# A change to a kernel

A Trainium2 kernel in raw Bass. Each change is traced through the code before it is run; then its result is given, and at the end why.

## The inputs

From the reference program:

~~~python
D_MODEL = 1024
BATCH = 1
SEQ = 256
DEPTH = 1
CHUNK = 64
D_SSM = D_MODEL // 2
SSM_GROUP = 16
N_GROUPS = D_SSM // SSM_GROUP
STATE = 64
N_HEADS = 8
HEAD_DIM = 64
D_ATTN = N_HEADS * HEAD_DIM
D_IN = D_SSM + 3 * D_ATTN
D_FF = 4 * D_MODEL
Q_BLOCK = 128
EPS = 1e-6
DT_MIN = 1e-3
DT_MAX = 1e-1
DEPTH_2 = 2
MLA_HEADS = 8
MLA_NOPE = 64
MLA_ROPE = 32
MLA_V = 64
MLA_Q_RANK = 256
MLA_KV_RANK = 128
NSA_HEADS = 8
NSA_KV_HEADS = 2
NSA_HPG = NSA_HEADS // NSA_KV_HEADS
NSA_HD = 64
NSA_ROT = NSA_HD // 4
L_CMP = 32
S_CMP = 16
CMP_HIDDEN = 128
L_SLC = 64
N_SEL = 16
WINDOW = 512
ROPE_THETA = 500000.0
D_FF_2 = 2816
ALPHA = (2 * DEPTH_2) ** 0.25
BETA = (8 * DEPTH_2) ** -0.25
LN_EPS = 1e-5
RMS_EPS = 1e-6
NEG = -1e30
BIG = 1e30
SPLITS = (MLA_Q_RANK, MLA_KV_RANK, MLA_ROPE, NSA_HEADS * NSA_HD, 6 * NSA_KV_HEADS * NSA_HD, 3 * NSA_HEADS, D_MODEL, D_MODEL)
D_IN_2 = sum(SPLITS)
_drawn_inputs = setup_inputs
def setup_inputs(seed=0):
    out = dict(first_inputs(seed))
    for name, value in second_inputs(seed + 1).items():
        if name != "x":
            out[name + "_2"] = value
    return out
def setup_inputs(seed=0):
    import zlib
    import numpy as np
    out = dict(_drawn_inputs(seed))
    spreads = {}
    factors = {'norm_mix': 5.144,
     'A_re': 64.0,
     'A_im': 3.159,
     'log_dt': 3.368,
     'B_re': 4.492,
     'B_im': 4.495,
     'C_re': 4.512,
     'C_im': 4.514,
     'b_glu': 8.0,
     'b_gate': 8.0,
     'norm_mlp': 3.25,
     'norm_final': 2.691,
     'q_norm_g_2': 8.0,
     'kv_norm_g_2': 8.0,
     'cmp_pe_k_2': 8.0,
     'cmp_k_w1_2': 3.432,
     'cmp_k_b1_2': 37.444,
     'cmp_k_w2_2': 3.366,
     'cmp_pe_v_2': 6.732,
     'cmp_v_b1_2': 8.0}
    for name, (base, spread) in spreads.items():
        noise = np.random.default_rng([zlib.crc32(name.encode()), seed]).standard_normal(out[name].shape)
        drawn = base * np.exp(spread * noise) if base else spread * noise
        out[name] = __import__('jax').numpy.asarray(drawn.astype(out[name].dtype))
    for name, factor in factors.items():
        out[name] = (out[name] * factor).astype(out[name].dtype)
    return out
~~~

## The kernel

This version passes the check below. Parts that the changes do not touch are left out, as marked.

~~~python
from contextlib import ExitStack
import numpy as np
import concourse.bass as bass
from concourse import mybir
F32 = mybir.dt.float32
F32R = mybir.dt.float32r
BF16 = mybir.dt.bfloat16
ALU = mybir.AluOpType
ACT = mybir.ActivationFunctionType
AX = mybir.AxisListType
P = 128
T = 256
NTT = T // P
D = 1024
KD = D // P
DS = 512
KS = DS // P
HEADS = 8
# ... lines 19 to 25 left out
SLAB = 2048
WCOLS = SLAB // KD
# ... lines 28 to 33 left out
Q_RANK, KV_RANK, ROPE_M = 256, 128, 32
# ... lines 35 to 63 left out
SLABS1 = FF1 // (2 * P)
SLABS2 = FF2 // (2 * P)
# ... lines 66 to 87 left out
def plan():
    slabs, used, last = [], [0, 0, 0], [1, 2]
    def oldest():
        return 3 - sum(last)
    def add(what, part, slot=None):
# ... lines 93 to 98 left out
    where = {}
    def mark(name):
        where[name] = len(slabs)
# ... lines 102 to 161 left out
def hybrid_ssm_attention_kernel(nc, a, out):
    slabs, where = plan()
    for n, (_, _, slot, _u) in enumerate(slabs):
# ... lines 165 to 168 left out
    for what, part, slot, _u in slabs:
        total[slot] += num_loads(what, part)
        loads_so_far.append(total[slot])
    with ExitStack() as ctx:
# ... lines 173 to 176 left out
        banks = ctx.enter_context(nc.psum_tensor("bank", [P, 8, 512], F32))
        bank = [banks[:, i, :] for i in range(8)]
        raw = sb("raw", [P, 3, SLAB])
        wh = sb("wh", [P, 3, SLAB], F32R)
        wl = sb("wl", [P, 3, SLAB], F32R)
# ... lines 182 to 185 left out
        uh, ul = u_parts[:, :, 0, :], u_parts[:, :, 1, :]
        bh = sb("bh", [P, KD, T], F32R)
        bl = sb("bl", [P, KD, T], F32R)
# ... lines 189 to 192 left out
        act_out = sb("act_out", [P, 2, T])
        hid = sb("hid", [P, 2, T])
# ... lines 195 to 208 left out
        earlier = sb("earlier", [P, P], BF16)
# ... lines 210 to 226 left out
        used = [sem(f"used{i}") for i in range(3)]
        dve_chain, act_chain, pool_chain = sem("dve_chain"), sem("act_chain"), sem("pool_chain")
        dve_n, act_n, pool_n = [0], [0], [0]
# ... lines 230 to 240 left out
        norm_out = sem("norm_out")
# ... lines 242 to 256 left out
        gate_half, gate_sum = sem("gate_half"), sem("gate_sum")
        up_half_out, up_sum = sem("up_half_out"), sem("up_sum")
        hid_ready = sem("hid_ready")
        tile_done, tile_half = sem("tile_done"), sem("tile_half")
        hid_step = sem("hid_step")
        hid_turned, relu_done = sem("hid_turned"), sem("relu_done")
        lin_free = [sem("lin_free0"), sem("lin_free1")]
        def two(b):
            return b[:, :].rearrange("p (a t) -> p a t", a=2)
        def chain(eng, count, s, ins):
            count[0] += 1
            ins.then_inc(s, 1)
            eng.wait_ge(s, count[0])
        def slab_view(buf, slot, kt, c):
            return buf[:, slot, 0:kt * c].rearrange("p (k c) -> p k c", c=c)
# ... lines 272 to 275 left out
        def slab_loads(what, part, slot):
# ... lines 277 to 299 left out
            if what == "in2":
# ... lines 301 to 303 left out
                if i == 1:
                    n1, n2 = KV_RANK + ROPE_M, 3 * HEADS
# ... lines 306 to 335 left out
        def sp_slab(sp, n, part=None, more=0):
            what, p0, slot, u = slabs[n]
            part = p0 if part is None else part
            if not (isinstance(more, int) and u + more == 0):
                sp.wait_ge(split[slot], more + u)
# ... lines 341 to 350 left out
        def act_round(act, n, more=0):
            what, part, slot, u = slabs[n]
            act.wait_ge(raw_full[slot], more * 16 + 16 * loads_so_far[n])
            if not (isinstance(more, int) and u + more == 0):
                act.wait_ge(used[slot], more + u)
            for src, dst in zip(slab_pieces(raw, n, False), slab_pieces(wh, n, True)):
                ins = act.copy(dst, src)
            ins.then_inc(rounded[slot], 1)
        def dve_split(dve, n, more=0):
            what, part, slot, u = slabs[n]
            dve.wait_ge(rounded[slot], more + u + 1)
            for src, upper, dst in zip(slab_pieces(raw, n, False), slab_pieces(wh, n, True), slab_pieces(wl, n, True)):
                ins = dve.tensor_tensor(dst, src, upper.bitcast(F32), ALU.subtract)
            ins.then_inc(split[slot], 1)
        def act_round_half(act, n, j):
            _w, _p, slot, u = slabs[n]
            if j == 0:
                act.wait_ge(raw_full[slot], 16 * loads_so_far[n])
                act.wait_ge(used[slot], u)
            c = slice(j * SLAB // 2, (j + 1) * SLAB // 2)
            ins = act.copy(wh[:, slot, c], raw[:, slot, c])
            if j == 1:
                ins.then_inc(rounded[slot], 1)
        def dve_split_quarter(dve, n, j):
            _w, _p, slot, u = slabs[n]
# ... lines 376 to 379 left out
            ins = dve.tensor_tensor(wl[:, slot, c], raw[:, slot, c], wh[:, slot, c].bitcast(F32), ALU.subtract)
            if j == 3:
                ins.then_inc(split[slot], 1)
        def pe_slab(pe, n, more=0):
            slot, u = slabs[n][2:]
            pe.wait_ge(split[slot], more + u + 1)
            return slot
        def mm3(pe, o, wa, wb, xa, xb, start, stop, swap=False):
            for n, (w, x) in enumerate(((wa, xa), (wa, xb), (wb, xa))):
                if swap:
                    w, x = x, w
                mm = pe.matmul(o, w, x, start=start and n == 0, stop=stop and n == 2, skip_group_check=True)
            return mm
# ... lines 393 to 398 left out
        def rows_part(pe, slot, b0, xh, xl, k0, tt, half):
            t = slice(tt * P, (tt + 1) * P)
            for k in range(2):
                mm = mm3(pe, two(bank[b0 + 2 * tt + half]), xh[:, k0 + k, t], xl[:, k0 + k, t],
                         feats(slab_view(wh, slot, 2, D)[:, k, :], half), feats(slab_view(wl, slot, 2, D)[:, k, :], half), False, False)
            return mm
        def rows_pe(pe, slot, b0, xh, xl, k0, j):
# ... lines 406 to 409 left out
            mm.then_inc(used[slot], 1)
        def rows_two(pe, b0, j, wait_a, wait_b):
# ... lines 412 to 419 left out
            mm.then_inc(used[slot_a], 1)
# ... lines 421 to 423 left out
            rows_part(pe, slot_b, b0, *b, 1, 1).then_inc(used[slot_b], 1)
        def ffn_pe(pe, n0, iters, has_up, ih0, j):
            per = 3 if has_up else 2
            net = net_index(j)
            def up_half(n, more, b, by_tile=False, turn=None):
                slot = pe_slab(pe, n, more)
                def upper(f, k):
                    return pe.matmul(two(bank[b + f]), slab_view(wh, slot, KD, WCOLS)[:, k, f * P:(f + 1) * P],
                                     u_parts[:, k, :, :], start=k == 0, stop=False, skip_group_check=True)
                def lower(f, k):
                    return pe.matmul(bank[b + f][:, 0:T], slab_view(wl, slot, KD, WCOLS)[:, k, f * P:(f + 1) * P], uh[:, k, :],
                                     start=False, stop=k == KD - 1, skip_group_check=True)
                for f in range(2):
                    for k in range(KD):
                        upper(f, k)
                    for k in range(KD):
                        mm = lower(f, k)
                    if by_tile and f == 0:
                        mm.then_inc(tile_done, 1)
                    if turn is not None and f == 0:
                        turn_product(turn)
                mm.then_inc(used[slot], 1)
            def turn_product(b):
                pe.wait_ge(hid_step, 2 * ih0 + 1)
                for f in range(2):
                    for tt in range(NTT):
# ... lines 450 to 459 stand in the diff
                rows_pe(pe, slot, 0, hh, hl, 0, j)
            def last_hidden(n, i, xh, xl):
                slot = pe_slab(pe, n)
                pe.wait_ge(hid_ready, i + ih0 + 1)
# ... lines 464 to 473 stand in the diff
                pe.wait_ge(res_copy_act, 4)
                gate(n1, b=6, turn=5)
            down(n1 + 1, 0)
            if has_up:
                up_half(n1 + 2, 0, 6)
            with pe.Fori(2, iters - 1, 1) as i:
                gate(n1, i - 1, i)
                down(n1 + 1, i - 1, i - 1)
# ... lines 482 to 489 stand in the diff
        def ffn_split(eng, do, n0, iters, has_up, epilogue, opening, then=None):
# ... lines 491 to 498 stand in the diff
            def turn(i, more, at):
                step(at, "gate", i, more)
                step(at + 1, "down", i - 1, more)
                if has_up:
                    step(at + 2, "up", i, more)
            opening()
            with eng.Fori(2, iters - 2, 1) as i:
                turn(i, i - 1, n1)
            turn(iters - 2, 0, n1 + per * (iters - 3))
            last = n1 + per * (iters - 2)
            do(eng, last + 2)
            epilogue("gate", last, iters - 1, 0)
            if last + 3 < len(slabs):
                do(eng, last + 3)
            if then is not None:
                then("gate", iters - 1)
            if has_up:
                epilogue("up", last + 1, iters - 1, 0)
                if last + 4 < len(slabs):
                    do(eng, last + 4)
            epilogue("down", last + per - 1, iters - 2, 0)
            epilogue("down", last + per, iters - 1, 0)
        def net_index(j):
            return 0 if j == 2 else gated_net(j) + 1
        def gated_net(j):
            return 2 * ((j - 3) // 3) + (j - 3) % 3 // 2
        gate_z, up_z = gates[:, 0:2, :], gates[:, 2:4, :]
        def halves(b):
            return [banks[:, b:b + 2, h * T:(h + 1) * T] for h in range(2)]
        def seed(act, j, b0, scale, tt):
            if b0 == 4:
                act.wait_ge(bank_zero, (j - 1) // 3 + 1)
            else:
                act.wait_ge(norm_out, parts_count(j - 1, 1, 1))
            if j == 2:
                act.wait_ge(res_copy_act, 4)
            for half in range(2):
                ins = act.activation(two(bank[b0 + 2 * tt + half]), feats(res_tok[:, tt, :], half), ACT.Copy, scale=scale)
            ins.then_inc(seeded, 1)
        def ffn_act_engine(act, n0, iters, has_up, ih0, j, scale):
            net = net_index(j)
            def epilogue(what, n, i, more):
                if what == "down":
# ... lines 542 to 551 stand in the diff
                    act.copy(up_z, halves(6)[1]).then_inc(up_half_out, 1)
                    return
                if not (isinstance(i, int) and i == 0):
                    act.wait_ge(hid_ready, i + ih0)
                b = 6 if isinstance(i, int) and i == 1 and not has_up else 4
                act.copy(gate_z, halves(b)[1]).then_inc(gate_half, 1)
            def silu(what, i):
                if what == "gate" and has_up:
                    act.wait_ge(gate_sum, i + (ih0 - net))
                    act.activation(act_out[:, :, :], gate_z, ACT.Silu).then_inc(ffn_act, 1)
            def first_step(n, function, s):
                wait_used(act, n)
                act.activation(act_out[:, :, :], two(bank[4]), function).then_inc(s, 1)
            def round_product(b):
                act.wait_ge(hid_turned, net + 1)
                act.copy(hh[:, :, :], two(bank[b])).then_inc(hid_step, 1)
            def opening_gated():
# ... lines 569 to 574 left out
                epilogue("gate", n0 + 2, 1, 0)
                seed(act, j, 0, scale, 1)
                silu("gate", 1)
# ... lines 578 to 580 left out
            def opening_plain():
                act_round(act, n0 + 2)
                first_step(n0, ACT.Relu, relu_done)
                for tt in range(NTT):
                    seed(act, j, 0, scale, tt)
                round_product(5)
                epilogue("gate", n0 + 1, 1, 0)
                act_round(act, n0 + 3)
                act_round(act, n0 + 4)
            ffn_split(act, act_round, n0, iters, has_up, epilogue, opening_gated if has_up else opening_plain, then=silu)
# ... lines 591 to 596 stand in the diff
                    dve.tensor_tensor(gate_z, gate_z, halves(b)[0], ALU.add).then_inc(gate_sum, 1)
                    if has_up or not (isinstance(i, int) and i == iters - 1):
                        return
                if has_up and what == "down":
                    return
                if not has_up and what == "down":
                    i = i + 1
                    if isinstance(i, int) and i >= iters - 1:
                        return
# ... lines 606 to 612 stand in the diff
                    dve.tensor_tensor(bl[:, 0, :], hid[:, 0, :], bh[:, 0, :].bitcast(F32), ALU.subtract)
                    dve.wait_ge(up_half_out, i + (ih0 - SLABS1 + 1 - net))
                    dve.tensor_tensor(up_z[:, 1, :], up_z[:, 1, :], bank[7][:, 0:T], ALU.add).then_inc(up_sum, 1)
                    dve.wait_ge(up_sum, i + (ih0 - SLABS1 + 1 - net))
                    dve.tensor_tensor(hid[:, 1, :], act_out[:, 1, :], up_z[:, 1, :], ALU.mult).then_inc(hid_step, 1)
                    dve.wait_ge(hid_step, 2 * i + (2 * ih0 + 1))
                    dve.tensor_copy(bh[:, 1, :], hid[:, 1, :]).then_inc(hid_step, 1)
                    dve.wait_ge(hid_step, 2 * i + (2 * ih0 + 2))
                    dve.tensor_tensor(bl[:, 1, :], hid[:, 1, :], bh[:, 1, :].bitcast(F32), ALU.subtract).then_inc(hid_ready, 1)
                    return
                if has_up:
                    dve.wait_ge(up_half_out, i + (ih0 - SLABS1 + 1 - net))
                    dve.tensor_tensor(up_z, up_z, halves(6)[0], ALU.add).then_inc(up_sum, 1)
                    dve.wait_ge(up_sum, i + (ih0 - SLABS1 + 1 - net))
                    dve.wait_ge(ffn_act, i + (ih0 - SLABS1 + 1))
                    dve.tensor_tensor(hid[:, :, :], act_out[:, :, :], up_z, ALU.mult).then_inc(hid_step, 1)
                else:
                    if what == "down":
                        slot, u = slabs[n][2:]
                        dve.wait_ge(used[slot], more + u + 1)
                    dve.wait_ge(gate_sum, i + (ih0 - net))
                    dve.scalar_tensor_tensor(out=hid[:, :, :], in0=gate_z, scalar=0.0, in1=gate_z,
                                             op0=ALU.max, op1=ALU.mult).then_inc(hid_step, 1)
                dve.wait_ge(hid_step, 2 * i + (2 * ih0 + 1))
                last = isinstance(i, int) and i == iters - 1
                xh, xl = (bh[:, 0:2, :], bl[:, 0:2, :]) if last else (hh[:, :, :], hl[:, :, :])
                dve.tensor_copy(xh, hid[:, :, :]).then_inc(hid_step, 1)
                dve.wait_ge(hid_step, 2 * i + (2 * ih0 + 2))
                dve.tensor_tensor(xl, hid[:, :, :], xh.bitcast(F32), ALU.subtract).then_inc(hid_ready, 1)
            def lower_product(b):
                dve.wait_ge(hid_step, 2 * ih0 + 2)
                dve.tensor_tensor(hl[:, :, :], two(bank[b]), hh[:, :, :].bitcast(F32), ALU.subtract).then_inc(hid_ready, 1)
            def opening_gated():
                dve_split(dve, n0 + 3)
# ... lines 647 to 653 stand in the diff
                dve_split(dve, n0 + 5)
                epilogue("up", n0 + 4, 1, 0)
                dve_split(dve, n0 + 6)
            def opening_plain():
                dve.wait_ge(relu_done, 1)
                dve.tensor_tensor(hid[:, :, :], act_out[:, :, :], act_out[:, :, :], ALU.mult).then_inc(hid_step, 1)
                dve_split(dve, n0 + 2)
                lower_product(5)
                epilogue("gate", n0 + 1, 1, 0)
# ... lines 663 to 665 left out
            ffn_split(dve, dve_split, n0, iters, has_up, epilogue, opening_gated if has_up else opening_plain)
        BIG = ["mix1", "mlp1", "final1"] + [(w, l) for l in range(LAYERS) for w in ("fa", "mix", "fb")]
        BIG = {name: j for j, name in enumerate(BIG)}
# ... lines 669 to 684 left out
        LAST_SLAB = [None, where["out1"] + 3, where["ffn1"] + 2 * SLABS1 - 1]
        for l in range(LAYERS):
            LAST_SLAB += [where[("fa", l)] + 3 * SLABS2 - 1, where[("out2", l)] + 3, where[("fb", l)] + 3 * SLABS2 - 1]
        def out_count(j, tt, half):
            return 4 * (j - 1) + 2 * tt + half + 1
        def parts_count(j, tt, half):
            return KD + out_count(j, tt, half)
# ... lines 692 to 699 left out
        def big_act(act, j, next_round, eps):
            def round_half(tt):
                c = slice(tt * P, (tt + 1) * P)
                for half in range(2):
                    act.wait_ge(turned, 2 + out_count(j, tt, half))
                    act.copy(uh[:, 4 * half:4 * half + 4, c],
                             bank[2 * tt + half].rearrange("p (k t) -> p k t", k=4)).then_inc(norm_h, 1)
            act.activation(affine[:, 0, 1:2], quarter[:, 1:2], ACT.Sqrt)
            for tt in range(NTT):
# ... lines 709 to 713 left out
                if j == 1:
                    for half in range(2):
                        act.wait_ge(tok_out, out_count(j, tt, half))
                        act.copy(res_tok[:, tt, half * 512:(half + 1) * 512], z_sums(j, tt, half)).then_inc(res_copy_act, 1)
# ... lines 718 to 726 left out
        def big_stats(dve, j, rms, tt):
            link = lambda ins: chain(dve, dve_n, dve_chain, ins)
            link(half_stats(dve, j, tt, 1))
            ins = dve.bn_aggr(moments[:, tt, :], bn6[:, tt, :, :])
            if rms:
# ... lines 732 to 735 left out
        def big_out(dve, j, rms, tt):
            link = lambda ins: chain(dve, dve_n, dve_chain, ins)
            if not rms:
                dve.wait_ge(tok_stats, 2 * j + tt + 1)
            for half in range(2):
                c = slice(half * 512, (half + 1) * 512)
                if not rms:
                    link(dve.scalar_tensor_tensor(out=y_tok[:, tt, c], in0=z_sums(j, tt, half), scalar=moments[:, tt, 0:1],
                                                  in1=gain_t[:, c], op0=ALU.subtract, op1=ALU.mult))
# ... lines 745 to 747 left out
                if rms:
# ... lines 749 to 751 left out
                    ins = dve.scalar_tensor_tensor(out=res_tok[:, tt, c], in0=y_tok[:, tt, c], scalar=affine[:, tt, 0:1],
                                                   in1=bias_t[:, c], op0=ALU.mult, op1=ALU.add)
                ins.then_inc(tok_out, 1)
        def big_lower(dve, j, tt):
            c = slice(tt * P, (tt + 1) * P)
            for half in range(2):
                k = slice(4 * half, 4 * half + 4)
# ... lines 759 to 765 stand in the diff
                big_stats(dve, j, rms, tt)
                big_out(dve, j, rms, tt)
# ... lines 768 to 774 stand in the diff
                v = scaled_tile(k)
                chain(dve, dve_n, dve_chain, dve.tensor_copy(uh[:, k, :], v))
                dve.tensor_tensor(ul[:, k, :], v, uh[:, k, :].bitcast(F32), ALU.subtract).then_inc(norm_out, 1)
        def gain_loads(sp, j):
            g, b = {1: ("norm_mlp", None), 2: ("norm_final", None)}.get(j, ({3: "ln_f1", 4: "ln_mix", 5: "ln_f2"}[3 + j % 3],) * 2)
            if b is None:
                src = a[g] if j == 2 else a[g][0]
                sp.dma_start(gain_t, src.rearrange("(o d) -> o d", o=1).to_broadcast([P, D])).then_inc(gain_in, 16)
# ... lines 783 to 802 left out
        def norm_act(act, idx, tb, kt, scale, y, o_h, meanwhile=None):
            act.wait_ge(var_done, idx + 1)
            act.activation(rstd[:, :], bank[6][:, T:2 * T], ACT.Sqrt, scale=scale, bias=quarter[:, 1:2]).then_inc(root_done, 1)
            if meanwhile is not None:
                meanwhile()
            for k in range(kt):
                act.wait_ge(scaled, tb + k + 1)
                act.copy(o_h(k), y(k)).then_inc(small_h, 1)
        def norm_dve(dve, idx, tb, kt, gain, y, o_h, o_l):
            dve.wait_ge(root_done, idx + 1)
            chain(dve, dve_n, dve_chain, dve.reciprocal(rstd[:, :], rstd[:, :]))
            for k in range(kt + 2):
# ... lines 815 to 817 left out
                if k >= 2:
                    dve.wait_ge(small_h, tb + k - 1)
                    dve.tensor_tensor(o_l(k - 2), y(k - 2), o_h(k - 2).bitcast(F32), ALU.subtract).then_inc(small_out, 1)
# ... lines 821 to 824 left out
        tile_u = lambda k: uh[:, k, :]
        tile_l = lambda k: ul[:, k, :]
# ... lines 827 to 832 left out
        rows_in = flat(act_out)
# ... lines 834 to 837 left out
        c_nat = [flat(hid).rearrange("p (i a s) -> p i a s", i=4, a=2), flat(stat).rearrange("p (i a s) -> p i a s", i=4, a=2)]
# ... lines 839 to 864 left out
        def used_by(n):
            return slabs[n][2], slabs[n][3] + 1
        def wait_used(eng, n):
            slot, c = used_by(n)
            eng.wait_ge(used[slot], c)
        def lin_pe(pe, n, b, ready=None, kt=KD, c=WCOLS, tiles=2, xa=tile_u, xb=tile_l, inc=True):
            slot = pe_slab(pe, n)
            order = [(f, k) for f in range(tiles) for k in range(kt)]
            if ready is not None:
                order.sort(key=lambda x: x[1])
            for f, k in order:
                if ready is not None and f == 0:
                    ready(k)
                mm = mm3(pe, bank[b + f // 2][:, (f % 2) * T:(f % 2 + 1) * T],
                         slab_view(wh, slot, kt, c)[:, k, f * P:(f + 1) * P],
                         slab_view(wl, slot, kt, c)[:, k, f * P:(f + 1) * P],
                         xa(k), xb(k), k == 0 and (f % 2 == 0 or ready is None), k == kt - 1)
# ... lines 882 to 900 stand in the diff
                f, k = divmod(q, KD)
                mm = mm3(pe, bank[b][:, f * T:(f + 1) * T],
                         slab_view(wh, slot, KD, WCOLS)[:, k, f * P:(f + 1) * P],
                         slab_view(wl, slot, KD, WCOLS)[:, k, f * P:(f + 1) * P],
                         uh[:, k, :], ul[:, k, :], q == 0, k == KD - 1)
            if j == 3:
                mm.then_inc(used[slot], 1)
        def lin_tokens(pe, n, b, c0, width, c, kt=KD, at=0, xa=uh, xb=ul):
            slot = slabs[n][2]
            for tt in range(NTT):
                for k in range(kt):
                    mm = mm3(pe, bank[b][:, at + tt * width:at + (tt + 1) * width],
                             xa[:, k, tt * P:(tt + 1) * P], xb[:, k, tt * P:(tt + 1) * P],
                             slab_view(wh, slot, kt, c)[:, k, c0:c0 + width],
                             slab_view(wl, slot, kt, c)[:, k, c0:c0 + width], k == 0, k == kt - 1)
            return mm
        N_IN1, N_GATE1, N_GLU, N_UP1, N_OUT1, N_FFN1 = (where[w] for w in ("in1", "gate1", "glu", "up1", "out1", "ffn1"))
# ... lines 918 to 937 left out
        def b1_sp(sp):
            for tt in range(NTT):
                sp.dma_start(res_tok[:, tt, :], a["x"][0].rearrange("(a p) d -> p a d", p=P)[:, tt, :]).then_inc(x_in[tt], 16)
            for n in range(N_FFN1):
# ... lines 942 to 954 left out
            n0 = N_FFN1
# ... lines 956 to 959 left out
            with sp.Fori(1, SLABS1, 1) as i:
# ... lines 961 to 964 left out
            sp_slab(sp, n0 + 2 * SLABS1 - 1)
        def pool_consts(pool):
            def link(ins):
                chain(pool, pool_n, pool_chain, ins)
# ... lines 969 to 1003 left out
        def start_vectors(eng, names):
            for name in names:
# ... lines 1006 to 1011 left out
                eng.dma_start(rows_in[r0:r0 + src.shape[0], 0:P], src).then_inc(vec_in, 16)
# ... lines 1013 to 1054 left out
        def b1_dve_params(dve):
# ... lines 1056 to 1063 left out
            dve.tensor_tensor(col(FRAC), col(TURNS), col(WHOLE), ALU.subtract).then_inc(prep_dve, 1)
# ... lines 1065 to 1139 left out
        def dve_phase(dve, i):
# ... lines 1141 to 1143 left out
            dve.tensor_tensor(s, s, c, ALU.subtract).then_inc(ph_ready, 1)
# ... lines 1145 to 1176 left out
        def dve_state(dve, s):
# ... lines 1178 to 1187 left out
            dve.tensor_tensor(hid[:, :, :], two(bank[s % 2]), sin2, ALU.mult).then_inc(bu_free, 1)
# ... lines 1189 to 1198 left out
            dve.tensor_tensor(p[:, 2:4, :], act_out[:, :, :], sin2, ALU.mult).then_inc(prod_done, 1)
# ... lines 1200 to 1255 left out
        def act_o(act, j):
            act.wait_ge(av_done, 2 * j + 2)
            act.copy(bh[:, KS + j, :], bank[6][:, 0:T]).then_inc(o_half, 1)
        def dve_o(dve, j):
            dve.wait_ge(o_half, j + 1)
            dve.tensor_tensor(bl[:, KS + j, :], bank[6][:, 0:T], bh[:, KS + j, :].bitcast(F32), ALU.subtract).then_inc(o_taken, 1)
        def pe_slab1(pe, g, half=None):
# ... lines 1263 to 1268 left out
            if g == 0:
                lin_pe(pe, n, b, lambda k: pe.wait_ge(norm_out, k + 1))
# ... lines 1271 to 1279 left out
            if half != 0:
                mm.then_inc(used[slot], 1)
# ... lines 1282 to 1401 left out
        def act_up(act, n0, r, q):
            p = q // 2
            if q % 2:
                for f in range(2):
                    k = 4 * p + 2 * f
                    act.wait_ge(merged_sum, 4 * r + 2 * p + f + 1)
                    act.copy(uh[:, k:k + 2, :], merged[:, k:k + 2, :]).then_inc(merged_h, 1)
# ... lines 1409 to 1415 left out
        def dve_merge(dve, r, p, read):
# ... lines 1417 to 1420 left out
            for f, k in enumerate(two_tiles):
                dve.wait_ge(merged_h, 4 * r + 2 * p + f + 1)
                dve.tensor_tensor(ul[:, k, :], merged[:, k, :], uh[:, k, :].bitcast(F32), ALU.subtract).then_inc(merged_l, 1)
# ... lines 1424 to 1428 left out
        def act_evict(act, g):
            wait_used(act, N_IN1 + g)
            b = bank[4 + g % 2]
            if g < 2:
                act.copy(us[:, 2 * g:2 * g + 2, :], two(b)).then_inc(lin_free[g % 2], 1)
            elif g < 8:
                o = (qT[:, 2 * (g - 2):2 * (g - 2) + 2, :] if g < 4 else kT[:, 2 * (g - 4):2 * (g - 4) + 2, :] if g < 6
                     else v_tok[:, :, (g - 6) * WCOLS:(g - 5) * WCOLS])
                act.activation(o, two(b), ACT.Copy, scale=SCALE_N if g < 4 else 1.0).then_inc(lin_free[g % 2], 1)
# ... lines 1438 to 1442 left out
        def b1_act(act):
# ... lines 1444 to 1457 left out
            for half in range(2):
                c = slice(half * SLAB // 2, (half + 1) * SLAB // 2)
                act.copy(wh[:, 0, c], raw[:, 0, c]).then_inc((first_half, rounded[0])[half], 1)
            act.wait_ge(prep_dve, 2)
            for k in range(KD):
                act.wait_ge(turned, k // 4 + 1)
                if k >= 4:
                    act.wait_ge(norm_out, k - 3)
# ... lines 1466 to 1538 left out
            for i in range(2):
                link(act.activation(us[:, 2 * i:2 * i + 2, :], us[:, 2 * i:2 * i + 2, :], ACT.Gelu_apprx_tanh))
                act.copy(bh[:, 2 * i:2 * i + 2, :], us[:, 2 * i:2 * i + 2, :]).then_inc(gelu_h, 1)
# ... lines 1542 to 1549 left out
            for i in range(2):
                act.wait_ge(glu_y, i + 1)
                act.copy(bh[:, 2 * i:2 * i + 2, :], us[:, 2 * i:2 * i + 2, :]).then_inc(glu_h, 1)
# ... lines 1553 to 1562 left out
            ffn_act_engine(act, N_FFN1, SLABS1, False, 0, 2, 0.5)
            big_act(act, 2, N_FFN1 + 2 * SLABS1 + 1, 1)
        def b1_dve(dve):
            link = lambda ins: chain(dve, dve_n, dve_chain, ins)
# ... lines 1567 to 1569 left out
            dve.tensor_tensor(wl[:, 0, c], raw[:, 0, c], wh[:, 0, c].bitcast(F32), ALU.subtract).then_inc(split[0], 1)
# ... lines 1571 to 1621 left out
            for i in range(2):
                dve.wait_ge(gelu_h, i + 1)
                dve.tensor_tensor(bl[:, 2 * i:2 * i + 2, :], us[:, 2 * i:2 * i + 2, :], bh[:, 2 * i:2 * i + 2, :].bitcast(F32),
                                  ALU.subtract).then_inc(gelu_l, 1)
# ... lines 1626 to 1634 left out
            for i in range(2):
                dve.wait_ge(glu_h, i + 1)
                dve.tensor_tensor(bl[:, 2 * i:2 * i + 2, :], us[:, 2 * i:2 * i + 2, :], bh[:, 2 * i:2 * i + 2, :].bitcast(F32),
                                  ALU.subtract).then_inc(glu_l, 1)
# ... lines 1639 to 1641 left out
            dve_gate(dve, N_UP1 + 3, 2, "A", 0, gated)
            dve_merge(dve, 0, 0, 3)
            dve_split(dve, N_OUT1 + 1)
            dve_gate(dve, N_UP1 + 4, 0, "A", 1, gated)
            dve_merge(dve, 0, 1, 4)
            for q in range(4):
                if q < 3:
# ... lines 1649 to 1655 stand in the diff
        kc, vc, ks, kw = (shared[:, 1024 + i * T:1024 + (i + 1) * T] for i in range(4))
        ksw = shared[:, 1024 + 2 * T:1024 + 4 * T].rearrange("p (a t) -> p a t", a=2)
        vsw = shared[:, 2048:2560].rearrange("p (w a d) -> p a w d", w=2, a=NTT)
        vs, vw = (shared[:, 2048 + i * T:2048 + (i + 1) * T].rearrange("p (a d) -> p a d", a=NTT) for i in range(2))
        vm = shared[:, 2560:3584].rearrange("p (a d) -> p a d", a=NTT)
        qm, km = sq, tmp
        cq = small[:, 0:512].rearrange("p (k t) -> p k t", k=2)
# ... lines 1663 to 1675 left out
        probs = [flat(hid)[:, 0:ATT], flat(act_out)[:, 0:ATT], late[:, 0:ATT], late[:, ATT:2 * ATT]]
        probs_t = [flat(stat)[:, 0:ATT], small[:, 768:768 + ATT], late[:, 2 * ATT:3 * ATT], late[:, 3 * ATT:4 * ATT]]
        p_cmp_t = small[0:N_CMP, 1344:3392]
        x_f = [flat(act_out)[:, 0:480], flat(hid)[:, 0:480]]
        x_halves = [[flat(t_)[:, 512 * i:512 * i + 480] for t_ in (bh, bl)] for i in range(2)]
# ... lines 1681 to 1703 left out
        def b2_ffn_sp(sp, l, tag):
# ... lines 1705 to 1707 left out
            with sp.Fori(1, SLABS2 - 1, 1) as i:
# ... lines 1709 to 1714 left out
            for n in range(3 * SLABS2 - 4, 3 * SLABS2):
                sp_slab(sp, n0 + n)
        def b2_sp(sp, l):
# ... lines 1718 to 1721 left out
            for n in range(where[("in2", l)], where[("fb", l)]):
                if n == where[("out2", l)]:
# ... lines 1724 to 1726 left out
            b2_ffn_sp(sp, l, "fb")
# ... lines 1728 to 1758 left out
        def pe_values(pe, l, p):
            pair = [unit(p, e) for e in range(2)]
            w = pair[0][4]
            first = w is None or w == 1
# ... lines 1763 to 1777 left out
                for e in range(2):
                    h = pair[e][3]
                    pe.matmul(o[e][:, 0:T], vcc[:, e * HD:(e + 1) * HD], p_cmp_t[:, h * T:(h + 1) * T], start=False, stop=True,
                              skip_group_check=True).then_inc(o_done, 1)
        def out_group(p):
            return p if p < HEADS // 2 else HEADS // 2 + (p - HEADS // 2) // 2
        def b2_pe(pe, l):
# ... lines 1785 to 1791 stand in the diff
                if i == 1:
                    pe.wait_ge(v_read, l + 1)
                elif i == 2:
                    pe.wait_ge(norm_in, norms[("q", l)][1] + 2)
                elif i >= 3:
                    pe.wait_ge(lin2[i % 2], 8 * l + (i - 1) // 2)
                slot = slabs[n][2]
                if i != 1:
                    lin_pe(pe, n, b)
                else:
                    pe_slab(pe, n)
                    c = KV_RANK + ROPE_M + 3 * HEADS
                    for k in range(KD):
                        mm3(pe, bank[b][:, 0:T], slab_view(wh, slot, KD, c)[:, k, 0:P], slab_view(wl, slot, KD, c)[:, k, 0:P],
                            uh[:, k, :], ul[:, k, :], k == 0, k == KD - 1)
                    for k in range(KD):
                        mm = mm3(pe, bank[b][0:56, T:2 * T], slab_view(wh, slot, KD, c)[:, k, P:c],
                                 slab_view(wl, slot, KD, c)[:, k, P:c], uh[:, k, :], ul[:, k, :], k == 0, k == KD - 1)
                    mm.then_inc(used[slot], 1)
# ... lines 1811 to 1825 left out
            slot = pe_slab(pe, n)
            for k in range(2):
                pe.wait_ge(small_out, qt + k + 1)
            for h in range(HEADS):
                for k in range(2):
                    mm = mm3(pe, bank[h // 2][0:QK_M, (h % 2) * T:(h % 2 + 1) * T],
                             slab_view(wh, slot, 2, HEADS * QK_M)[:, k, h * QK_M:(h + 1) * QK_M],
                             slab_view(wl, slot, 2, HEADS * QK_M)[:, k, h * QK_M:(h + 1) * QK_M],
                             hh[:, k, :], hl[:, k, :], k == 0, k == 1)
            mm.then_inc(used[slot], 1)
            pe_perm(pe, l, 3)
            pe.wait_ge(small_out, vt + 1)
            def cmp_hidden(i):
                n = where[("cmp", l)] + i
                slot = pe_slab(pe, n)
                pe.wait_ge(x_l, 2 * l + i + 1)
                xh, xl = (t_.rearrange("p (s c) -> p s c", s=16) for t_ in x_halves[i])
                for k in range(16):
                    mm = mm3(pe, bank[6 + i][0:2 * N_CMP, 0:P], slab_view(wh, slot, 16, P)[:, k, :], slab_view(wl, slot, 16, P)[:, k, :],
                             xh[:, k, :], xl[:, k, :], k == 0, k == 15, swap=True)
                mm.then_inc(used[slot], 1)
# ... lines 1847 to 1858 left out
            slot = pe_slab(pe, n)
            wk = lambda w_: slab_view(w_, slot, 1, 2 * HEADS * HD)[:, 0, :].rearrange("p (h c) -> p h c", h=HEADS)
            for tt in range(NTT):
                pe.wait_ge(lin2[tt], 8 * l + 3)
                c = slice(tt * P, (tt + 1) * P)
                mm = mm3(pe, bank[4 + tt][:, :], ckh[:, c], ckl[:, c], wk(wh)[:, :, HD:], wk(wl)[:, :, HD:], True, True)
            mm.then_inc(tok_done, 1)
            cmp_turn(1)
            for h in range(HEADS):
                if h % 2 == 0:
                    pe.wait_ge(m_sined, 4 * l + h // 2 + 1)
                mm = mm3(pe, bank[h // 2][0:HD, (h % 2) * T:(h % 2 + 1) * T], wk(wh)[:, h, 0:HD], wk(wl)[:, h, 0:HD], ckh[:, :], ckl[:, :],
                         True, True)
            mm.then_inc(used[slot], 1)
# ... lines 1873 to 1944 left out
        def act_turned(act, l, p, e):
# ... lines 1946 to 1949 left out
            act.copy(probs_t[2 * (p % 2) + e], bank[2 + e][:, 0:ATT]).then_inc(t_taken, 1)
# ... lines 1951 to 1963 left out
        def act_gates(act, l, i):
            wait_used(act, where[("gate2", l)] + i)
            act.activation(gates[:, 2 * i:2 * i + 2, :], two(bank[4 + i % 2]), ACT.Tanh, scale=0.5).then_inc(lin2[i % 2], 1)
        def b2_act(act, l):
            link = lambda ins: chain(act, act_n, act_chain, ins)
            nj = BIG[("fa", l)]
# ... lines 1970 to 1974 left out
            act.copy(vsw, bank[5].rearrange("p (a w d) -> p a w d", a=NTT, w=2)).then_inc(v_read, 1)
            for i in range(6):
# ... lines 1977 to 1985 left out
                if i == 0:
                    act.copy(cq, two(b)).then_inc(norm_in, 2)
                    idx, tb = norms[("q", l)]
                    norm_squares(act, tb, 2, lambda k: cq[:, k, :])
                elif i == 1:
                    act.copy(ckv, b[:, 0:T]).then_inc(norm_in, 1)
                    act.activation(gn_f, b[32:56, T:2 * T], ACT.Tanh, scale=0.5).then_inc(gn_in, 1)
                    act.copy(kpe, b[0:ROPE_M, T:2 * T]).then_inc(lin2[1], 1)
# ... lines 1994 to 1996 left out
                elif i in (2, 3):
                    act.activation(rope_raw[r % 2], two(b), ACT.Copy, scale=SCALE_N).then_inc(lin2[i % 2], 1)
# ... lines 1999 to 2001 left out
                elif i == 4:
                    act.copy(rope_raw[r % 2][:, 0, :], b[:, 0:T])
                    act.copy(vc, b[:, T:2 * T]).then_inc(lin2[0], 2)
                else:
                    act.copy(rope_raw[r % 2], two(b)).then_inc(lin2[1], 1)
# ... lines 2007 to 2011 left out
            act.wait_ge(tok_out, out_count(nj, 1, 1))
            for b in range(4):
                act.activation(qm[0:QK_M, 2 * b:2 * b + 2, :], two(bank[b])[0:QK_M], ACT.Copy, scale=SCALE_M).then_inc(m_read, 1)
            for i in range(2):
# ... lines 2016 to 2018 left out
                act.copy(ctok[i], bank[6 + i][0:2 * N_CMP, 0:P]).then_inc(ctok_in, 1)
            act_round(act, where[("ukv", l)] + 2)
            act.wait_ge(tok_done, l + 1)
            for tt in range(NTT):
                act.copy(vm[:, tt, :], bank[4 + tt][:, :]).then_inc(lin2[tt], 1)
# ... lines 2024 to 2028 left out
            for b in range(4):
                act.copy(km[0:HD, 2 * b:2 * b + 2, :], two(bank[b])[0:HD]).then_inc(km_k, 1)
# ... lines 2031 to 2035 left out
            for s in range(NP + 2):
# ... lines 2037 to 2046 left out
                if s >= 2 and group_ends(s - 2):
                    act.wait_ge(o_done, NU * l + 2 * (s - 1))
                    act.copy(bh[:, out_group(s - 2), :], bank[6][:, 0:T]).then_inc(o2_half, 1)
# ... lines 2050 to 2067 left out
        def dve_rope(dve, l, r):
# ... lines 2069 to 2074 left out
            dve.tensor_tensor(rope_tmp[:, 0:w, :], two(bank[7])[:, 0:w, :], bc(sin_n), ALU.mult).then_inc(bank7_free, 1)
# ... lines 2076 to 2097 left out
        def b2_dve(dve, l):
            link = lambda ins: chain(dve, dve_n, dve_chain, ins)
            TT = lambda o, x, y, op: link(dve.tensor_tensor(o, x, y, op))
            nj = BIG[("fa", l)]
            ffn_dve_engine(dve, where[("fa", l)], SLABS2, True, SLABS1 + 2 * l * SLABS2, nj)
            n0 = where[("in2", l)]
            big_dve(dve, nj, False, n0 + 1)
            dve_split(dve, n0 + 2)
            for i in range(7):
# ... lines 2107 to 2121 left out
                if i >= 5:
# ... lines 2123 to 2128 left out
                    dve.tensor_tensor(x_halves[c][1], x_f[c], x_halves[c][0].bitcast(F32), ALU.subtract).then_inc(x_l, 1)
# ... lines 2130 to 2133 left out
            for b in range(4):
                dve.wait_ge(m_perm, 4 * l + b + 1)
                dve.tensor_tensor(m_sin[r, 2 * b:2 * b + 2, :], two(bank[b])[r], bc(sin_m, r), ALU.mult).then_inc(m_sined, 1)
# ... lines 2137 to 2166 left out
            dve.tensor_tensor(s3, s3, bc3(c_sums[:, 0, :]), ALU.subtract).then_inc(cs_shift, 1)
# ... lines 2168 to 2174 left out
            for s in range(NP + 2):
# ... lines 2176 to 2187 left out
                if s >= 2 and group_ends(s - 2):
                    dve.wait_ge(o2_half, 8 * l + out_group(s - 2) + 1)
                    dve.tensor_tensor(bl[:, out_group(s - 2), :], bank[6][:, 0:T], bh[:, out_group(s - 2), :].bitcast(F32),
                                      ALU.subtract).then_inc(o2_taken, 1)
            for b in range(2):
                dve.wait_ge(lin2[b], 8 * (l + 1))
            for q in range(4):
                dve_split(dve, where[("proj", l)] + q + 2)
                dve_up(dve, where[("proj", l)], l + 1, q)
# ... lines 2197 to 2206 stand in the diff
            dve.wait_ge(gain_in, gains_loaded(J_LAST))
            for tt in range(NTT):
                half_stats(dve, J_LAST, tt, 0)
                big_stats(dve, J_LAST, False, tt)
                dve.wait_ge(tok_stats, 2 * J_LAST + tt + 1)
                for half in range(2):
                    dve.scalar_tensor_tensor(out=feats(y_tok[:, tt, :], half), in0=two(z_sums(J_LAST, tt, half)),
                                             scalar=moments[:, tt, 0:1], in1=feats(gain_t, half), op0=ALU.subtract, op1=ALU.mult)
# ... lines 2215 to 2275 left out
~~~

## The check

Each version is built for the chip and then run in the instruction-level simulator with its race detector on. The run must end, and the outputs must be finite and agree with the reference within bounds. A version can fail by a data race, a semaphore race, a deadlock, NaN or inf, wrong values, a read of memory that it has not written, or a refusal by the build. The simulator fills memory that was never written with NaN and refuses most reads of bytes that still belong to an earlier tile.

## Change 1, to the kernel above

~~~diff
--- before.py
+++ after.py
@@ -450,10 +450,10 @@
                         mm = pe.matmul(bank[b][:, f * T + tt * P:f * T + (tt + 1) * P], hid[:, tt, f * P:(f + 1) * P],
                                        ident[:, :], is_transpose=True, start=f + tt == 0, stop=True, skip_group_check=True)
                 mm.then_inc(hid_turned, 1)
-            def gate(n, more=0, i=None, b=4, turn=None):
+            def gate(n, more=0, i=None, b=4, turn=None, by_tile=False):
                 if i is not None:
                     pe.wait_ge(gate_sum, i + (ih0 - net - 1))
-                up_half(n, more, b, turn=turn)
+                up_half(n, more, b, by_tile, turn)
             def down(n, i, more=0):
                 slot = pe_slab(pe, n, more)
                 pe.wait_ge(hid_ready, i + ih0 + 1)
@@ -464,10 +464,9 @@
                 return slot, xh, xl, 0
             if not has_up:
                 pe.wait_ge(res_copy_act, 2)
-            first_tokens(pe, n0, 4, j - 1)
+            first_tokens(pe, (n0, n0 + 1) if has_up else (n0,), (4, 5), j - 1)
             n1 = n0 + (2 if has_up else 1)
             if has_up:
-                first_tokens(pe, n0 + 1, 6)
                 pe.wait_ge(ffn_act, ih0 - SLABS1 + 1)
                 gate(n1, turn=7)
             else:
@@ -482,8 +481,9 @@
                 if has_up:
                     up_half(n1 + 2, i - 1, 6)
             n1 += per * (iters - 2)
-            gate(n1, 0, iters - 1)
+            gate(n1, 0, iters - 1, by_tile=not has_up)
             if has_up:
+                pe.wait_ge(up_sum, iters - 1 + (ih0 - SLABS1 - net))
                 up_half(n1 + 1, 0, 6, by_tile=True)
             rows_two(pe, 0, j, lambda: last_hidden(n1 + per - 1, iters - 2, hh, hl),
                      lambda: last_hidden(n1 + per, iters - 1, bh, bl))
@@ -491,8 +491,10 @@
             per = 3 if has_up else 2
             n1 = n0 + per - 1
             def step(n, what, i, more=0):
+                if has_up:
+                    do(eng, n + 2, more)
                 epilogue(what, n, i, more)
-                if n + 2 < len(slabs):
+                if not has_up:
                     do(eng, n + 2, more)
                 if then is not None:
                     then(what, i)
@@ -542,10 +544,17 @@
                     return
                 slot, u = slabs[n][2:]
                 if what == "up" and isinstance(i, int) and i == iters - 1:
-                    act.wait_ge(tile_done, gated_net(j) + 1)
+                    act.wait_ge(tile_done, net + 1)
                     act.copy(up_z[:, 0, :], bank[6][:, T:2 * T]).then_inc(tile_half, 1)
                     act.wait_ge(used[slot], more + u + 1)
                     act.copy(up_z[:, 1, :], bank[7][:, T:2 * T]).then_inc(up_half_out, 1)
+                    return
+                if not has_up and isinstance(i, int) and i == iters - 1:
+                    act.wait_ge(hid_ready, i + ih0)
+                    act.wait_ge(tile_done, net + 1)
+                    act.copy(gate_z[:, 0, :], bank[4][:, T:2 * T]).then_inc(tile_half, 1)
+                    act.wait_ge(used[slot], more + u + 1)
+                    act.copy(gate_z[:, 1, :], bank[5][:, T:2 * T]).then_inc(gate_half, 1)
                     return
                 act.wait_ge(used[slot], more + u + 1)
                 if what == "up":
@@ -591,6 +600,35 @@
         def ffn_dve_engine(dve, n0, iters, has_up, ih0, j):
             net = net_index(j)
             def epilogue(what, n, i, more):
+                if what == "gate" and not has_up and isinstance(i, int) and i == iters - 1:
+                    link = lambda ins: chain(dve, dve_n, dve_chain, ins)
+                    for f in range(2):
+                        if f == 0:
+                            dve.wait_ge(tile_half, net + 1)
+                        else:
+                            dve.wait_ge(gate_half, i + (ih0 - net))
+                        ins = dve.tensor_tensor(gate_z[:, f, :], gate_z[:, f, :], bank[4 + f][:, 0:T], ALU.add)
+                        if f == 1:
+                            ins.then_inc(gate_sum, 1)
+                            dve.wait_ge(gate_sum, i + (ih0 - net))
+                        else:
+                            link(ins)
+                        ins = dve.scalar_tensor_tensor(out=hid[:, f, :], in0=gate_z[:, f, :], scalar=0.0, in1=gate_z[:, f, :],
+                                                       op0=ALU.max, op1=ALU.mult)
+                        if f == 1:
+                            ins.then_inc(hid_step, 1)
+                            dve.wait_ge(hid_step, 2 * i + (2 * ih0 + 1))
+                        else:
+                            link(ins)
+                        ins = dve.tensor_copy(bh[:, f, :], hid[:, f, :])
+                        if f == 1:
+                            ins.then_inc(hid_step, 1)
+                            dve.wait_ge(hid_step, 2 * i + (2 * ih0 + 2))
+                        else:
+                            link(ins)
+                        ins = dve.tensor_tensor(bl[:, f, :], hid[:, f, :], bh[:, f, :].bitcast(F32), ALU.subtract)
+                    ins.then_inc(hid_ready, 1)
+                    return
                 if what == "gate":
                     dve.wait_ge(gate_half, i + (ih0 - net))
                     b = 6 if isinstance(i, int) and i == 1 and not has_up else 4
@@ -606,7 +644,7 @@
                 if has_up and isinstance(i, int) and i == iters - 1:
                     link = lambda ins: chain(dve, dve_n, dve_chain, ins)
                     dve.wait_ge(ffn_act, i + (ih0 - SLABS1 + 1))
-                    dve.wait_ge(tile_half, gated_net(j) + 1)
+                    dve.wait_ge(tile_half, net + 1)
                     link(dve.tensor_tensor(up_z[:, 0, :], up_z[:, 0, :], bank[6][:, 0:T], ALU.add))
                     link(dve.tensor_tensor(hid[:, 0, :], act_out[:, 0, :], up_z[:, 0, :], ALU.mult))
                     link(dve.tensor_copy(bh[:, 0, :], hid[:, 0, :]))
@@ -647,7 +685,7 @@
                 dve_split(dve, n0 + 2)
                 wait_used(dve, n0 + 1)
                 dve.wait_ge(ffn_act, ih0 - SLABS1 + 1)
-                dve.tensor_tensor(hid[:, :, :], act_out[:, :, :], two(bank[6]), ALU.mult).then_inc(hid_step, 1)
+                dve.tensor_tensor(hid[:, :, :], act_out[:, :, :], two(bank[5]), ALU.mult).then_inc(hid_step, 1)
                 lower_product(7)
                 dve_split(dve, n0 + 4)
                 epilogue("gate", n0 + 2, 1, 0)
@@ -759,7 +797,7 @@
                 dve.wait_ge(norm_h, out_count(j, tt, half))
                 dve.tensor_tensor(ul[:, k, c], bank[2 * tt + half].rearrange("p (k t) -> p k t", k=4),
                                   uh[:, k, c].bitcast(F32), ALU.subtract).then_inc(norm_out, 1)
-        def big_dve(dve, j, rms, next_split):
+        def big_dve(dve, j, rms, next_split, split_first=False):
             dve.wait_ge(gain_in, gains_loaded(j))
             half_stats(dve, j, 0, 0)
             for tt in range(NTT):
@@ -768,7 +806,8 @@
                 if tt == 0:
                     half_stats(dve, j, 1, 0)
                 big_lower(dve, j, tt)
-            dve_split(dve, next_split)
+                if tt == (0 if split_first else 1):
+                    dve_split(dve, next_split)
         def start_parts(dve):
             for k in range(KD):
                 dve.wait_ge(norm_v, k + 1)
@@ -882,19 +921,21 @@
             if inc:
                 mm.then_inc(used[slot], 1)
             return mm
-        def first_tokens(pe, n, b, j=None):
-            slot = pe_slab(pe, n)
-            w, v = slab_view(wh, slot, KD, WCOLS), slab_view(wl, slot, KD, WCOLS)
+        def first_tokens(pe, ns, bs, j):
             for tt in range(NTT):
                 c = slice(tt * P, (tt + 1) * P)
-                if tt == 1 and j is not None:
+                if tt == 1:
                     turn_half(pe, j, 1)
-                for k in range(KD):
-                    if k % 4 == 0 and j is not None:
-                        pe.wait_ge(norm_out, parts_count(j, tt, k // 4))
-                    mm = mm3(pe, bank[b][:, tt * WCOLS:(tt + 1) * WCOLS], uh[:, k, c], ul[:, k, c], w[:, k, :], v[:, k, :],
-                             k == 0, k == KD - 1)
-            mm.then_inc(used[slot], 1)
+                for n, b in zip(ns, bs):
+                    slot = pe_slab(pe, n)
+                    w, v = slab_view(wh, slot, KD, WCOLS), slab_view(wl, slot, KD, WCOLS)
+                    for k in range(KD):
+                        if k % 4 == 0:
+                            pe.wait_ge(norm_out, parts_count(j, tt, k // 4))
+                        mm = mm3(pe, bank[b][:, tt * WCOLS:(tt + 1) * WCOLS], uh[:, k, c], ul[:, k, c], w[:, k, :], v[:, k, :],
+                                 k == 0, k == KD - 1)
+                    if tt == 1:
+                        mm.then_inc(used[slot], 1)
         def lin_quarter(pe, n, b, j):
             slot = slabs[n][2]
             for q in range(4 * j, 4 * j + 4):
@@ -1649,7 +1690,7 @@
                     dve_split(dve, N_OUT1 + q + 2)
             big_dve(dve, 1, True, N_OUT1 + 5)
             ffn_dve_engine(dve, N_FFN1, SLABS1, False, 0, 2)
-            big_dve(dve, 2, True, N_FFN1 + 2 * SLABS1 + 1)
+            big_dve(dve, 2, True, N_FFN1 + 2 * SLABS1 + 1, True)
         cos_n, sin_n, cos_m, sin_m = (tables[:, i * T:(i + 1) * T] for i in range(4))
         perm_n, perm_m = tables[:, 4 * T:4 * T + P], tables[:, 4 * T + P:4 * T + 2 * P]
         q_n = shared[:, 0:1024].rearrange("p (h t) -> p h t", h=HPG)
@@ -1785,7 +1826,7 @@
             nj = BIG[("fa", l)]
             ffn_pe(pe, where[("fa", l)], SLABS2, True, SLABS1 + 2 * l * SLABS2, nj)
             n0 = where[("in2", l)]
-            first_tokens(pe, n0, 5, nj)
+            first_tokens(pe, (n0,), (5,), nj)
             for i in range(6):
                 n = n0 + 1 + i
                 b = 4 + i % 2
@@ -2197,10 +2238,10 @@
             for q in range(4):
                 if q < 3:
                     dve_split(dve, where[("out2", l)] + q + 2)
-            big_dve(dve, nj + 1, False, where[("out2", l)] + 5)
+            big_dve(dve, nj + 1, False, where[("out2", l)] + 5, True)
             ffn_dve_engine(dve, where[("fb", l)], SLABS2, True, SLABS1 + (2 * l + 1) * SLABS2, nj + 2)
             if l < LAYERS - 1:
-                big_dve(dve, nj + 2, False, where[("fb", l)] + 3 * SLABS2 + 1)
+                big_dve(dve, nj + 2, False, where[("fb", l)] + 3 * SLABS2 + 1, True)
         J_LAST = 8
         def dve_output(dve):
             link = lambda ins: chain(dve, dve_n, dve_chain, ins)
~~~

### Trace

1. Hunks in order.
- `gate` gains `by_tile`, passed on to `up_half`.
- `first_tokens` takes tuples. Gated nets compute n0 and n0+1 together into banks 4 and 5 (before: 4, then 6).
- The last plain gate runs `by_tile`, and the last gated up waits on `up_sum`.
- `step` does `do(eng, n + 2)` before the epilogue in gated nets.
- Act epilogue: `tile_done` is counted by `net`, with a new branch for the last plain gate.
- DVE epilogue: a new branch per feature tile for the last plain gate; `tile_half` is counted by `net`.
- The opening multiply reads `two(bank[5])`.
- `big_dve` gains `split_first`, which puts the split after tile 0.
- `first_tokens` is rewritten, and callers are adapted (j=2, nj+1, nj+2, in2).

2. Signatures. `up_half(n, more, b, by_tile=False, turn=None)` receives `up_half(n, more, b, by_tile, turn)`, so the order agrees. The opening `gate(n1, turn=7)` leaves `by_tile` False. For plain nets `zip((n0,), (4, 5))` gives only (n0, 4); in2 gives (n0, 5).

3. Bank 5 on entry to a gated net. Are earlier results still there? `seed` with `b0 == 4` waits on `bank_zero` with (j-1)//3+1, so mix results plausibly stand in banks 4..7, tile 0 in 4 and 5. PE waits on `norm_out` at `parts_count(j, 0, 0)` before bank 4 and again at k=4. DVE issues `big_lower(dve, j, 0)` after `big_out(dve, j, rms, 0)`, whose two tok_out increments feed the turn that `norm_h` follows. Both halves of tile 0 have been read by then only if the first `norm_out` implies the half-1 read: `big_out` issues both halves before `big_lower`, and each non-rms multiply is linked. Bank 5 is free. After a feed-forward net the last readers of banks 4 and 5 feed `hid_ready`, the last down and so `norm_out`; those are ordered too.

4. Accumulation in banks 4 and 5. For tt=0, n0 accumulates in bank 4 columns 0..255 and completes before n0+1 starts bank 5. At tt=1, `k == 0` starts a group in columns 256..511. By the Trainium skill's PSUM page, `first_mm` clears the bits of the whole bank and not the data; tile 0's group is already complete, so its values stay. The banks do not interfere with each other.

5. Does the opening gate overwrite bank 5 while DVE reads it? `gate(n1, turn=7)` uses b=4, so f=0 writes bank 4 and f=1 writes bank 5. Bank 4 is read by the Silu `first_step`, and PE waits on `ffn_act` at ih0-SLABS1+1. Bank 5 is read by the hid multiply, which increments `hid_step` to 2*ih0+1. After f=0, `turn_product(turn)` runs `pe.wait_ge(hid_step, 2 * ih0 + 1)`, and only then does f=1 start. That line protects bank 5. Bank 7 takes the transpose; `up_half(n1 + 2, 0, 6)` comes after `down(n1 + 1, 0)`, which waits for the `hid_ready` raised by `lower_product(7)`.

6. `split_first`. PE now needs slab n0+1 split during tt=0, before `turn_half(pe, j, 1)`. If DVE split it after `big_lower(1)`, PE and DVE would wait on each other. Slab n0+1 is the `next_split` of j=2 (fa of layer 0), nj+1 (fb) and nj+2 (the next fa); all three pass True. j=1 and nj precede nets with one first slab and keep False. The split goes after `big_lower(0)` and before tile 1's `big_stats`.

7. That split needs `rounded[slot]` from Act before Act depends on tile 1. Act must already finish `round_half(0)` before tile 1's `big_stats`, since DVE's `big_lower(0)` needs `norm_h`. Where `big_act` rounds `next_round` is in the left-out lines 709 to 713 or 718 to 726. If it followed tile 1's work, Act, DVE and PE would wait in a circle. The printed lines do not show that; the point stays open as a risk.

8. Moved `do`. In the loop slabs rotate over three slots, so n+2 reuses the slot of n-1. There, at gate i the rounded slab is up i, waiting for `used` of up i-1; at down, gate i+1 waits for gate i; at up, down i waits for down i-1, which needs hid i-1, produced by the preceding up epilogue. None waits for the epilogue now behind it. First loop trip i=2: n = n0+5, so n0+7 is prepared, and the opening ended at n0+6. The last turn ends at last+1, and `do(eng, last + 2)` follows.

9. Which orders did the old placement give? Banks 6 and 7 for up i in the loop: PE runs `down(n1 + 1, i - 1, i - 1)` first, which waits for hid i-1, after DVE read bank 6. At the tail, gate and up follow with no down between, and the split of up iters-1 now precedes the up epilogue of iters-2. The added wait is iters-1+(ih0-SLABS1-net). DVE's own count for i=iters-2 is iters-2+(ih0-SLABS1+1-net), the same number. Act's copy precedes it through `up_half_out`, so both readers are covered.

10. Buffers under the move. hh and hl are rewritten after `up_half_out`, which follows `used` of up i, and PE issues up i after down i-1; matmuls complete in program order per the Trainium skill's TensorE page. act_out is guarded by Act's `hid_ready` wait at i+ih0 before the next gate copy and Silu.

11. Last plain gate, net 0, ih0=0, SLABS1=16, i=15. PE writes bank 4, increments `tile_done` to 1, then bank 5 and `used`. Act waits `hid_ready` 15: hid 14 comes from the down step in turn 14, which needs down 13 and gate 14, so waiting earlier makes no cycle. Act copies bank 4's upper part, `tile_half` 1; DVE then adds bank 4's lower part while PE writes bank 5, a different bank. After `used`, Act copies bank 5 and raises `gate_half` to 15; DVE waits for 15.

12. Counts there. `gate_sum` goes 14 to 15; `hid_step` 30 to 31 and 32, matching 2*15+1 and 2*15+2; `hid_ready` reaches 16, as `last_hidden` asks with i+ih0+1. The f=0 steps are linked by `chain`. The f=0 subtract has no increment of its own, but the linked and waited f=1 steps behind it and the FIFO queue put it before the last increment. The later down epilogues return since 14+1 >= 15.

13. `tile_done` and `tile_half` now count net 0 once, then each gated net once: j=3 gives net 1 and waits for 2; j=5 waits for 3, j=6 for 4, j=8 for 5. Act's early return skips nothing else: the new branch itself makes the waits and both copies.

14. New operands: one PSUM input per DVE add, F32 writes to SBUF or F32R tiles as before, and `two(bank[5])` has the shape of hid. Nothing new is illegal.

15. Weighing. The riskiest new access is the f=1 write of bank 5 by the opening gate; `pe.wait_ge(hid_step, 2 * ih0 + 1)` closes it. The remaining risk is a deadlock if Act rounds slab n0+1 too late, in lines left out. The printed lines form a consistent set, so a pass is expected.

Verdict before the run: it passes the check (chance of passing: 72 in 100).

### Result

The version passed the check. It also gave the right result on a Trainium2 chip.

## Why change 1 passed

A near version failed with a data race:

~~~text
PsumBankConflict: PSUM bank conflict (core 0): PE WRITE(bank) and the earlier Activation READ(bank) both use PSUM bank 6, partitions 0-31, and nothing orders them: the earlier instruction is Activation instruction #310 and engine PE is only synchronized with Activation instructions through #309.
Prior Instruction I-1144 : ACT TensorCopy wait:S[used0]>=34 out=[dt.float32@gates_set+512:[[4096, 128], [1, 512]]] in=[dt.float32@bank_set+3328:[[4096, 128], [512, 2], [1, 256]]]  update:S[up_half_out]++1
[cut]
~~~

From that version to this one:

~~~diff
--- before.py
+++ after.py
@@ -484,4 +484,5 @@
             gate(n1, 0, iters - 1, by_tile=not has_up)
             if has_up:
+                pe.wait_ge(up_sum, iters - 1 + (ih0 - SLABS1 - net))
                 up_half(n1 + 1, 0, 6, by_tile=True)
             rows_two(pe, 0, j, lambda: last_hidden(n1 + per - 1, iters - 2, hh, hl),
~~~

The tight place is the reuse of banks 6 and 7 by the last gated up product. With `do(eng, n + 2, more)` moved ahead of the epilogue, the up epilogue of iters-2 no longer comes before the rounding and split of the up slab of iters-1. PE's wait on that `split` therefore says nothing about the readers of the previous up result, and at the tail gate and up follow with no `down`, hence no `hid_ready` wait, between the two up products.

The added line `pe.wait_ge(up_sum, iters - 1 + (ih0 - SLABS1 - net))` restores the order. DVE raises `up_sum` to that value after adding `halves(6)[0]`, and before that it waits for Act's `up_half_out`.

The near version lacks only this line. Its message names an Activation read with `bank_set+3328`, stride 512, count 2, updating `up_half_out`: 3328 is 6*512+256, which is `halves(6)[1]` in `act.copy(up_z, halves(6)[1])`. PE knew Activation only through #309, and the read is #310. The PE instruction is not named; it is likely the first matmul of `up_half(n1 + 1, 0, 6, by_tile=True)`. The rule, that PE and Activation may not use one bank and quadrant unordered, comes from the message and from the Trainium skill's PSUM page.

The trace in hindsight. The forecast was right. Step 9 decided it: it saw that the split of the last up slab now precedes the up epilogue of iters-2, and recounted both `up_sum` values as iters-1+ih0-SLABS1-net; the near run confirms that this wait is needed. Step 15 ranked the bank 5 write as the riskiest access, while the message reports bank 6. Step 7 rested on left-out lines about where Act rounds the next slab; the pass settles that the check meets no deadlock there, and the correct chip run is a separate result. Step 3 partly guessed ("plausibly stand in banks 4..7"), since the definition of `z_sums` is not printed.

To carry over. When slab preparation is moved ahead of an epilogue, list each PSUM bank whose reuse was ordered only through that epilogue followed by the `split` wait, and check that the writer now waits on a semaphore raised after both the Activation and the DVE reads.
